# A change to a kernel

A Trainium2 kernel in raw Bass. Each change is traced through the code before it is run; then its result is given, and at the end why.

## The inputs

From the reference program:

~~~python
D_MODEL = 1024
BATCH = 1
SEQ = 512
DEPTH = 2
GRID_W = 64
CTX_LEN = 256
HEAD_DIM = 64
N_Q_HEADS = 8
N_KV_HEADS = 2
GQA_GROUP = N_Q_HEADS // N_KV_HEADS
ATTN_WIDTH = N_Q_HEADS * HEAD_DIM
KV_WIDTH = N_KV_HEADS * HEAD_DIM
CONV_GROUPS = 4
CONV_WIDTH = CONV_GROUPS * 64
CONV_K = 3
FOURIER_GROUPS = 4
FOURIER_GROUP_DIM = 64
FOURIER_WIDTH = FOURIER_GROUPS * FOURIER_GROUP_DIM
N_BRANCHES = 3
D_FF = 4 * D_MODEL
Q_BLOCK = 128
ROPE_THETA = 10000.0
ROPE_HALF = HEAD_DIM // 2
EPS = 1e-6
N_MOD = 6
OFF_B = 0
OFF_C = OFF_B + CONV_WIDTH
OFF_X = OFF_C + CONV_WIDTH
OFF_F = OFF_X + CONV_WIDTH
OFF_Q = OFF_F + FOURIER_WIDTH
OFF_K = OFF_Q + ATTN_WIDTH
OFF_V = OFF_K + KV_WIDTH
OFF_G = OFF_V + KV_WIDTH
IN_WIDTH = OFF_G + N_BRANCHES * D_MODEL
N_EVEN = (DEPTH + 1) // 2
N_ODD = DEPTH // 2
CONF_WIDTH = D_MODEL // 2
CONF_KERNEL = 31
LRU_WIDTH = D_MODEL // 2
LRU_HEADS = 8
LRU_HEAD_DIM = LRU_WIDTH // LRU_HEADS
LRU_CONV = 4
LRU_C = 8.0
AB_OUT = CONF_WIDTH + LRU_WIDTH
def setup_inputs(seed=0):
    out = dict(first_inputs(seed))
    for name, value in second_inputs(seed + 1).items():
        if name != "x":
            out[name + "_2"] = value
    return out
def setup_inputs(seed=0):
    import zlib
    import numpy as np
    out = dict(_drawn_inputs(seed))
    spreads = {}
    factors = {'ctx': 2.874,
     'g_q': 8.0,
     'g_k': 8.0,
     'conf_ln_b_2': 3.896,
     'lru_b_a_2': 22.341,
     'lru_b_x_2': 8.0}
    for name, (base, spread) in spreads.items():
        noise = np.random.default_rng([zlib.crc32(name.encode()), seed]).standard_normal(out[name].shape)
        drawn = base * np.exp(spread * noise) if base else spread * noise
        out[name] = __import__('jax').numpy.asarray(drawn.astype(out[name].dtype))
    for name, factor in factors.items():
        out[name] = (out[name] * factor).astype(out[name].dtype)
    return out
~~~

## The kernel

This version passes the check below. Parts that the changes do not touch are left out, as marked.

~~~python
from contextlib import ExitStack
import numpy as np
import concourse.bass as bass
from concourse import mybir
F32 = mybir.dt.float32
F32R = mybir.dt.float32r
ALU = mybir.AluOpType
ACT = mybir.ActivationFunctionType
AX_X = mybir.AxisListType.X
P = 128
D = 1024
KB = D // P
SEQ = 512
CTX = 256
DEPTH = 2
HEAD = 64
N_HEADS = 8
N_MOD = 6
# ... lines 19 to 21 left out
R = 4
TILE = KB * P
# ... lines 24 to 30 left out
HALF_GROUPS = {(0, "ctx"): (0, 8, 16), (0, "main"): (1, 0, 0), (1, "main"): (1, 0, 0)}
# ... lines 32 to 36 left out
    return max(n for n, (a, b, _) in enumerate(MOD_STEPS) if (a, b) == (i, k))
# ... lines 38 to 41 left out
M_ORDER = (6, 7, 0, 1, 2, 3, 4, 5)
# ... lines 43 to 46 left out
DVE_TAPS = (0,) + tuple(range(17, CONF_WIDTH))
PAD = 16
AB_GATE_TILE = (5, 7, 10, 12)
AB_LRU, AB_GELU, AB_TAPS, AB_TILES = 8, 13, 17, 25
# ... lines 51 to 65 stand in the diff
        ("c", 8), ("c_ctx", 8), ("b_mod0", 48), ("b_mod1", 48),
        ("g1_0", 8), ("g1_1", 8), ("g2_0", 8), ("g2_1", 8),
        ("w_conv0", 6), ("w_conv1", 6), ("gq0", 1), ("gq1", 1), ("gk0", 1), ("gk1", 1),
        ("pre_mix0", 8), ("pre_mix1", 8), ("post_mix0", 8), ("post_mix1", 8),
# ... lines 70 to 73 left out
    ):
        cols[name] = (at, n)
        at += n
    return cols, at
VCOL, N_VCOL = vector_columns()
def plan():
    steps, at = [], 0
    def add(kind, n, layer=0, stream="main"):
# ... lines 82 to 117 left out
def stream_tiles(w):
    out = []
    def cols(m, first, n):
        part = m[:, first:first + n * P].reshape(KB, P, n, P)
# ... lines 122 to 130 left out
    def mix(length):
        half, kts = length // 2, length // 2 // P
        k, rows = np.arange(half), []
        for parity in range(2):
            ang = 2 * np.pi * (np.outer(k, 2 * k + parity) % length) / length
            big = np.stack([np.cos(ang), -np.sin(ang)]) / np.sqrt(length)
            rows.append(big.astype(np.float32).reshape(2 * kts, P, half))
        rows = np.concatenate(rows).transpose(1, 0, 2).reshape(P, -1)
        for i in range(0, rows.shape[1], TILE):
            t = np.zeros((P, TILE), np.float32)
            part = rows[:, i:i + TILE]
# ... lines 142 to 154 stand in the diff
                out.append(np.concatenate(both).reshape(KB, P, P).transpose(1, 0, 2).reshape(P, TILE))
    def lru_gates():
        t = np.zeros((P, 2, 4, P), np.float32)
        for i, name in enumerate(("lru_w_a_2", "lru_w_x_2")):
# ... lines 159 to 161 left out
        return t.reshape(P, TILE)
    def ffn(gate, up, down):
        for first, n in FFN_GROUPS:
# ... lines 165 to 167 left out
            for m in range(KB):
                t = np.zeros((P, TILE), np.float32)
                part = down[first * P:(first + n) * P, m * P:(m + 1) * P]
                t[:, :n * P] = part.reshape(n, P, P).transpose(1, 0, 2).reshape(P, n * P)
                out.append(t)
    for kind, layer, stream, at in plan()[0]:
# ... lines 174 to 190 left out
        elif kind == "merge":
            cols(w["w_in"][layer], 14 * P + 2 * D, 8)
            for m in range(0, KB, 2):
                both = [w["w_attn_out"][layer][:, n * P:(n + 1) * P] for n in (m, m + 1)]
# ... lines 195 to 230 left out
            for h in range(1, 8):
                cols(w["ml_w_in_2"][0], D + h * P, 1)
                cols(w["ml_w_in_2"][0], 2 * D + (h - 1) * P, 1)
            cols(w["ml_w_in_2"][0], 2 * D + 7 * P, 1)
# ... lines 235 to 240 stand in the diff
    def put(name, v):
        at, n = VCOL[name]
        t[:, at:at + n] = np.asarray(v).reshape(n, P).T
    put("c", w["c"])
# ... lines 245 to 286 left out
class Counts:
    def __init__(self):
        self.n, self.i, self.per, self.at = {}, None, {}, {}
    def now(self, sem, more=0):
        n = self.n.get(id(sem), 0) + more
        if self.i is not None and id(sem) in self.per:
            return self.i * self.per[id(sem)] + n
        assert self.i is None or n - more == self.at.get(id(sem), 0), "a count that changes in a loop"
        return n
    def next(self, sem, n=1):
        self.n[id(sem)] = self.n.get(id(sem), 0) + n
        return self.now(sem)
    def enter(self, i, per):
        self.at = dict(self.n)
# ... lines 301 to 307 left out
def build(nc, ws, vecs, mats, ropes, x_in, ctx_in, bv_in, out, upto=None):
    steps, n_tiles = plan()
    if upto is not None:
        n_tiles = steps[upto][3]
        steps = steps[:upto]
    with ExitStack() as stack:
        def sb(name, shape, dt=F32):
            return stack.enter_context(nc.sbuf_tensor(name, shape, dt))
        def sem(name):
            return stack.enter_context(nc.semaphore(name))
        raw = sb("raw", [P, R, TILE])
        w_hi = sb("w_hi", [P, R, TILE], F32R)
        w_lo = sb("w_lo", [P, R, TILE], F32R)
        x = sb("x", [P, KB, SEQ])
        xc = sb("xc", [P, KB, CTX])
        h_hi = sb("h_hi", [P, KB, SEQ], F32R)
        h_lo = sb("h_lo", [P, KB, SEQ], F32R)
        y_hi = sb("y_hi", [P, KB, SEQ], F32R)
        y_lo = sb("y_lo", [P, KB, SEQ], F32R)
        z = sb("z", [P, 16, SEQ])
        kv = sb("kv", [P, 12, SEQ], F32R)
        scr = sb("scr", [P, 4, SEQ])
        vec = sb("vec", [P, N_VCOL])
        mat = sb("mat", [P, 4 * P])
        mod = sb("mod", [P, DEPTH, N_MOD * KB, 2])
        gain = sb("gain", [P, DEPTH, 2, 2, KB])
# ... lines 334 to 341 stand in the diff
        decay = sb("decay", [P, 4])
        unused_root = sb("unused_root", [P, 1])
        unused_exp = sb("unused_exp", [P, 1])
        ones_r = sb("ones_r", [P, P], F32R)
        ident_r = sb("ident_r", [P, P], F32R)
        head_pick = sb("head_pick", [P, P])
        v_bias = sb("v_bias", [P, 8])
        o_bias = sb("o_bias", [P, 8])
        half_b = sb("half_b", [P, 8])
        half_ba = sb("half_ba", [P, 4])
        half_bx = sb("half_bx", [P, 4])
        half_decay = sb("half_decay", [P, 4])
        bank = [stack.enter_context(nc.psum_tensor(f"bank{i}", [P, SEQ], F32)) for i in range(4, 8)]
        ring = stack.enter_context(nc.psum_tensor("ring", [P, R, SEQ], F32))
        ones, ident, head_ones, causal = (mat[:, i * P:(i + 1) * P] for i in range(4))
# ... lines 357 to 393 left out
        lo_ready = sem("lo_ready")
        consts = sem("constants_ready")
# ... lines 396 to 410 left out
        s_silu = sem("conditions_activated")
# ... lines 412 to 420 left out
        s_gate_read = sem("fill_read_by_scalar")
# ... lines 422 to 476 left out
        s_acc = sem("squares_summed")
# ... lines 478 to 482 left out
        s_first_cols = sem("first_mod_columns_ready")
        s_xc_sq = sem("ctx_squares_ready")
        s_first_shift = sem("first_shift_ready")
        s_x_sq = sem("x_squares_ready")
        s_x_added = sem("x_squares_added")
# ... lines 488 to 493 stand in the diff
        s_out = sem("stored")
        block = stack.enter_context(nc.Block())
        def length(stream):
            return SEQ if stream == "main" else CTX
        def x_of(stream):
            return x if stream == "main" else xc
        def first_row(i, half):
            return ring[:, 2 * i + half, :]
# ... lines 502 to 541 left out
        def gate_out(i):
            m, branch = M_ORDER[i // 2], i % 2
            return scr[:, m % 2, :] if branch else z[:, m, :]
        def attn_gate(m):
            return z[:, 12 + m if m < 4 else 4 + m, :]
        class Fill:
            def __init__(self, layer, stream, first, shares):
                self.first, self.T, self.layer, self.of = first, length(stream), layer, HALF_GROUPS[layer, stream][0]
                self.tiles = fill_tiles(layer, stream)
                self.job, self.reader, self.columns = [], [], {}
                n = {"act": 0, "dve": 0}
# ... lines 553 to 580 stand in the diff
                assert len(self.ends) == shares + 1
            def share(self, i):
                return [divmod(s, 8) for s in range(self.ends[i], self.ends[i + 1])]
# ... lines 584 to 590 stand in the diff
            pro, per = shares(stream)
            return Fill(layer, stream, first, pro + per * N_HEADS)
        def branch_read(fl, pair_):
# ... lines 594 to 601 stand in the diff
        def fill_bank(h, i):
            job = 1 + 3 * h + (0 if h == 7 else i)
            return bank[2][:, :] if job % 2 else ring[:, 3, :]
        def turned_bank(h):
# ... lines 606 to 634 left out
        def grouped(eng, n, first, body, C, per=None, size=R):
# ... lines 636 to 651 left out
        def at(ap, block, off):
# ... lines 653 to 656 left out
        def _(sp):
            sp.dma_start(vec[:, :], vecs).then_inc(s_vec, 16)
            for t in range(FIRST):
                if t in FIRST_IN_RING:
                    sp.wait_ge(s_first, FIRST_IN_RING[t] + 1)
                sp.dma_start(first_tile(t), ws[t]).then_inc(s_first_in[t], 16)
                if t == R - 1:
                    sp.dma_start(mat[:, :], mats).then_inc(s_mat, 16)
                if t == 2 * R - 2:
                    sp.dma_start(xc[:, :, :], ctx_in.rearrange("(k p) t -> p k t", p=P)).then_inc(s_ctx, 16)
                    sp.dma_start(bias_rows, bv_in.rearrange("o (h p) -> (o h) p", p=P)).then_inc(s_bv, 16)
            for u, t in enumerate((0, *FIRST_IN_RING)):
# ... lines 669 to 674 stand in the diff
            def loads(a, b):
                with sp.Fori(0, (b - a) // R, 1) as i:
                    for u in range(R):
                        sp.wait_ge(w_ready, i * R + (a + u - R + 1))
                        sp.dma_start(raw[:, u, :], ws[bass.ds(i * R + (a + u), 1)].rearrange("o p n -> (o p) n"))\
                            .then_inc(loaded[u], 16)
            def mod_load(tile):
                if tile >= MOD_BUFFERS:
                    sp.wait_ge(s_mod_read, mod_last(*divmod(tile - MOD_BUFFERS, KB)) + 1)
                sp.dma_start(mod_weights(tile), ws[n_tiles + tile]).then_inc(s_mod_in[tile % MOD_BUFFERS], 16)
# ... lines 685 to 697 left out
            for k in range(KB):
                sp.wait_ge(s_x, 3 * KB + k + 1)
                sp.dma_start(out[k * P:(k + 1) * P, :], x[:, k, :]).then_inc(s_out, 16)
            sp.wait_ge(s_out, 16 * KB)
        @block.scalar
        def _(act):
            C = Counts()
            def split(c, off=0):
# ... lines 706 to 710 left out
                nc.scalar.activation(w_hi[:, t % R, :], raw[:, t % R, :], ACT.Copy).then_inc(w_hi_ready, 1)
            def done(c, off=0):
                act.wait_ge(tile_done, off + (c + 1 + R))
# ... lines 714 to 726 left out
            def upper(n, src, dst, bias=None):
                for k in range(n):
                    act.wait_ge(t_ready, C.next(t_ready))
                    if bias is None:
                        nc.scalar.activation(dst(k), src(k), ACT.Copy).then_inc(hi_ready, 1)
# ... lines 732 to 756 left out
            def ab(first):
# ... lines 758 to 762 left out
                def recurrent_upper(b):
                    act.wait_ge(s_rec, b + 1)
                    nc.scalar.activation(y_hi[:, 4 + b, :], xv[:, b, :], ACT.Copy).then_inc(s_rec_hi, 1)
                def value(n, b):
                    tile(n, z[:, b, :], ACT.Identity, half_b[:, b:b + 1], 0.5)
                def gate(n, b):
                    tile(n, z[:, 4 + b, :], ACT.Tanh, half_b[:, 4 + b:5 + b], 0.5)
                def conv_input_upper(b):
                    act.wait_ge(s_ci, b + 1)
                    nc.scalar.activation(cin_hi[:, b, PAD:], z[:, b, :], ACT.Copy).then_inc(s_ci_hi, 1)
# ... lines 773 to 807 left out
                def lru_upper(b):
                    act.wait_ge(s_lru, b + 1)
                    nc.scalar.activation(y_hi[:, 4 + b, :], xv[:, b, :], ACT.Copy).then_inc(s_lru_hi, 1)
# ... lines 811 to 855 left out
                for b in range(4):
                    act.wait_ge(s_ln, b + 1)
                    nc.scalar.activation(y_hi[:, b, :], z[:, 4 + b, :], ACT.Silu, bias=v("ln_b", b)).then_inc(act_own, 1)
                    C.next(act_own)
                    nc.scalar.activation(z[:, 4 + b, :], z[:, 4 + b, :], ACT.Silu, bias=v("ln_b", b)).then_inc(s_conf_hi, 1)
            def mix_out(layer, first):
                for u in range(KB):
# ... lines 863 to 869 left out
                    nc.scalar.activation(z[:, u, :], ring[:, c % R, :], ACT.Copy).then_inc(evac, 1)
                split(first + KB)
            def residual_parts(i, first, gain):
                begun(first)
                for k in range(KB):
                    act.wait_ge(s_x, C.next(s_x))
                    nc.scalar.activation(h_hi[:, k, :], x[:, k, :], ACT.Copy, scale=v(gain, k)).then_inc(hi_ready, 1)
# ... lines 877 to 879 left out
                for u in range(4):
# ... lines 881 to 883 left out
                    nc.scalar.activation(first_raw(u), ring[:, c % R, :], ACT.Copy).then_inc(post, 1)
                act.wait_ge(ss_ready, C.next(ss_ready))
                column_roots(SEQ)
            def ffn(layer, first):
# ... lines 888 to 891 left out
                nc.scalar.activation(h_rstd, bank[0][:, :], ACT.Copy).then_inc(s_h_rstd, 1)
                split(first + 6)
                for m in range(2):
                    act.wait_ge(s_scaled, scaled_before[i] + m + 1)
                    nc.scalar.activation(scr[:, m, :], scr[:, m, :], ACT.Silu).then_inc(evac, 1)
                for u in range(4, FFN_TILES):
# ... lines 898 to 905 left out
                    nc.scalar.activation(g, g, ACT.Silu).then_inc(evac, 1)
            def query_key_parts(h, first=0, last=4):
# ... lines 908 to 912 left out
                for o, src, scale in parts[first:last]:
                    nc.scalar.activation(o, src, ACT.Copy, scale=scale).then_inc(s_qk_hi, 1)
# ... lines 915 to 930 left out
            def ml_in(first):
# ... lines 932 to 935 left out
                nc.scalar.activation(h_rstd, bank[0][:, :], ACT.Copy).then_inc(s_h_rstd, 1)
                split(first + 5)
                f_rows = slice(32, 40)
                rows = [scr[f_rows, n, :] for n in range(2)]
# ... lines 940 to 956 left out
                nc.scalar.activation(rows[1], rows[1], ACT.Ln, bias=mat[f_rows, 0:1]).then_inc(s_act, 1)
# ... lines 958 to 986 left out
            def step(ins):
                ins.then_inc(act_own, 1)
                act.wait_ge(act_own, C.next(act_own))
            def mlstm(first):
                prod0 = C.now(s_prod)
                def upper_part(n):
# ... lines 993 to 997 left out
                    nc.scalar.activation(kv[:, 8 + 2 * (k % 2), j], scr[:, 2 + k % 2, j], ACT.Copy).then_inc(s_prod_hi, 1)
# ... lines 999 to 1011 left out
                def fill(h, n):
# ... lines 1013 to 1020 left out
                    if t % 2 or h == 7:
                        nc.scalar.activation(z[:, 8 + h, :], fill_bank(h, 1), ACT.Tanh, bias=o_bias[:, h:h + 1],
                                             scale=0.5).then_inc(s_gate_read, 1)
                    else:
                        nc.scalar.activation(z[:, 15, :], fill_bank(h, 0), ACT.Identity, bias=v_bias[:, h + 1:h + 2])\
                            .then_inc(s_gate_read, 1)
# ... lines 1027 to 1064 left out
                for h in range(N_HEADS):
                    act.wait_ge(s_normed, h + 1)
                    nc.scalar.activation(y_hi[:, h, :], head_out(h), ACT.Copy).then_inc(hi_ready, 1)
# ... lines 1068 to 1083 left out
            def first_mod(first):
                def row(i):
                    act.wait_ge(s_first, KB * (2 - i))
                    nc.scalar.activation(first_rows(i)[:, 0, :], first_row(i, 0), ACT.Copy).then_inc(s_first_rows, 1)
                act.wait_ge(s_ctx, 16)
                for k in range(KB):
                    nc.scalar.activation(xc_squares[:, k * CTX:(k + 1) * CTX], xc[:, k, :], ACT.Square).then_inc(s_xc_sq, 1)
# ... lines 1091 to 1102 left out
            def v_tile(stream, c):
# ... lines 1104 to 1106 left out
                nc.scalar.activation(z[:, 13, :T], bank[2][:, :T], ACT.Copy).then_inc(evac, 1)
            def v_upper(stream):
# ... lines 1109 to 1111 left out
                nc.scalar.activation(v_hi[:, kt:kt + T // P, :, 0:HEAD].rearrange("p k g d -> p (k g) d"),
                                     bank[3][:, :T].rearrange("p (k d) -> p k d", d=HEAD),
                                     ACT.Copy).then_inc(hi_ready, 1)
            def head_tile(layer, stream, c, n, ss0):
# ... lines 1116 to 1122 left out
                nc.scalar.activation(z[:, b, :T], ring[:, c % R, :T], ACT.Copy, scale=g).then_inc(evac, 1)
            def head_roots(n, T, ss0, rot0=None):
# ... lines 1125 to 1129 left out
                nc.scalar.activation(scr[:, 0, :w * HEAD].rearrange("p (g d) -> p g d", d=HEAD),
                                     head_rstd(n, w).rearrange("p (g o) -> p g o", o=1).to_broadcast([P, w, HEAD]),
                                     ACT.Copy).then_inc(s_head_rows, 1)
# ... lines 1133 to 1140 left out
            def front(layer, stream, first):
                T, nf = length(stream), mix_tiles(stream)
                def z_tile(c, block):
                    split(c)
                    done(c)
                    nc.scalar.activation(z[:, block, :T], ring[:, c % R, :T], ACT.Copy).then_inc(evac, 1)
# ... lines 1147 to 1156 left out
                for tt in range(T // P):
                    nc.scalar.activation(y_hi[:, 4 + tt, :], bank[tt][:, :], ACT.Copy).then_inc(hi_ready, 1)
# ... lines 1159 to 1183 left out
            def attention(layer, stream, first):
# ... lines 1185 to 1188 left out
                def fill(i):
                    for t, k in fl.share(i):
                        (kind, n), c = fl.tiles[t], first + t
# ... lines 1192 to 1195 left out
                        if kind == "gate":
                            done(c)
                            if n % 2 and n >= 4:
                                act.wait_ge(s_fill_read, read0 + branch_read(fl, n // 4 - 1))
                            if n == 4:
                                act.wait_ge(s_free, C.next(s_free))
# ... lines 1202 to 1211 stand in the diff
                    r, ps = h % 4 * 32, bank[2 + h % 2]
                    nc.scalar.activation(z[s, Z_Q + b, :T], ps[0:HEAD, :T], ACT.Copy).then_inc(s_on, 1)
                    nc.scalar.activation(scr[r:r + 1, 2 + h // 4, :T], ps[HEAD:HEAD + 1, :T], ACT.Copy)\
                        .then_inc(s_on, 1)
                def shift(h):
                    act.wait_ge(s_mrow, C.next(s_mrow))
                    act.wait_ge(s_q, C.next(s_q, 2))
                    nc.scalar.activation(y_lo[SHIFT:SHIFT + 1, 6 + h % 2, :T], bank[2 + h % 2][0:1, :T], ACT.Copy,
# ... lines 1220 to 1283 left out
            def merge(layer, stream, first):
                T = length(stream)
                def gate(m):
# ... lines 1287 to 1298 left out
                for j in range(4):
                    split(first + KB + j)
                    for m in (2 * j, 2 * j + 1):
                        act.wait_ge(t_ready, C.next(t_ready))
                        nc.scalar.activation(h_hi[:, m, :T], z[:, m, :T], ACT.Copy, scale=0.5).then_inc(hi_ready, 1)
# ... lines 1304 to 1321 left out
            def kv_norm1(first):
# ... lines 1323 to 1327 left out
                nc.scalar.activation(ctx_k_square, ring[:, first % R, :CTX], ACT.Square).then_inc(sq_ready, 1)
                nc.scalar.activation(z[:, CTX_K, :CTX], ring[:, first % R, :CTX], ACT.Copy, scale=v("gk1")).then_inc(evac, 1)
                norm(1, "main", first, 0)
                done(first + 1)
                nc.scalar.activation(z[:, 13, :CTX], ring[:, (first + 1) % R, :CTX], ACT.Copy).then_inc(evac, 1)
                split(first + 1)
            def kv_tail():
                head_roots(0, CTX, C.now(ss_ready))
                v_upper("ctx")
                C.next(ss_ready)
            act.sem_inc(w_hi_ready, FIRST)
            act.wait_ge(s_vec, 16)
# ... lines 1340 to 1346 stand in the diff
            for n, (kind, layer, stream, first) in enumerate(steps):
                if kind == "mod":
                    first_mod(first + FIRST)
                elif kind == "x_roots":
# ... lines 1351 to 1386 left out
        def _(pe):
# ... lines 1388 to 1433 left out
            def x_spread():
                pe.wait_ge(s_x_rstd, 1)
                for tt in range(SEQ // P):
                    m = nc.tensor.matmul(bank[3][:, tt * P:(tt + 1) * P], first_main[:, tt:tt + 1].to_broadcast([P, P]),
                                         ident, start=True, stop=True)
                m.then_inc(s_x_spread, 1)
            def column_sums(T, is_summed, at_block, done=ss_ready):
                for k in range(1 if is_summed else KB):
                    if is_summed:
                        pe.wait_ge(s_acc, C.next(s_acc))
# ... lines 1444 to 1449 left out
                    m.then_inc(done, 1)
            def spread_rstd(T, spread):
                pe.wait_ge(s_rstd, C.next(s_rstd))
                for tt in range(T // P):
                    m = nc.tensor.matmul(spread[:, tt * P:(tt + 1) * P], rstd_cols[:, tt:tt + 1].to_broadcast([P, P]),
                                         ident, start=True, stop=True)
# ... lines 1456 to 1458 left out
            def first_mod():
                def columns(i):
# ... lines 1461 to 1464 left out
                    m.then_inc(s_first_cols, 1)
                pe.wait_ge(s_silu, 1)
                for t in range(FIRST):
                    i, k = 1 - t // KB, t % KB
                    pe.wait_ge(s_first_in[t], 16)
                    quad = slice(32 * (k % 4), 32 * (k % 4) + 32)
                    for half in range(2):
                        m = nc.tensor.matmul(first_row(i, half)[quad, :], c_wide[:, k, :],
                                             first_tile(t)[:, half * SEQ:(half + 1) * SEQ], start=k < 4, stop=k >= 4)
                    m.then_inc(s_first, 1)
                    if t == KB + 2:
                        pe.wait_ge(s_mat, 16)
                        pe.wait_ge(consts, 2)
                        pe.wait_ge(s_bv, 16)
                        column_sums(CTX, True, 0)
                        C.next(root_ready, CTX // P)
                        nc.tensor.matmul(bias_columns, bias_rows, ident[0:8, 0:8], start=True, stop=True)
                    if t == KB + 3:
                        columns(1)
                    if t == KB + 4:
                        spread_rstd(CTX, bank[0])
                columns(0)
                pe.wait_ge(lo_ready, C.next(lo_ready))
            def x_sums():
                pe.wait_ge(s_x_added, KB)
                for tt in range(4):
                    m = nc.tensor.matmul(bank[3][:, tt:tt + 1], x_total[:, tt // 2, tt % 2 * P:(tt % 2 + 1) * P],
                                         ones[:, 0:1], start=True, stop=True)
                m.then_inc(s_x_sum, 1)
            def v_turned(stream, at_post):
                T = length(stream)
                pe.wait_ge(post, at_post)
                for tt in range(T // P):
                    s = slice(tt * P, (tt + 1) * P)
                    m = nc.tensor.matmul(bank[3][:, s], z[:, 13, s], ident, start=True, stop=True)
# ... lines 1500 to 1535 left out
            def front(layer, stream, first):
# ... lines 1537 to 1561 left out
                half, nkt = T // 2, T // 2 // P
# ... lines 1563 to 1601 left out
            def attention(layer, stream, first):
# ... lines 1603 to 1612 left out
                def bank_free(job):
                    if job >= 2:
                        by, n = fl.reader[job - 2]
                        if by == "act":
                            pe.wait_ge(s_gate_read, act0 + n)
                        else:
                            pe.wait_ge(s_fill_read, dve0 + n)
                def fill(i):
                    for t, k in fl.share(i):
                        (kind, n), c, job = fl.tiles[t], first + t, fl.job[t]
                        if k == 0:
                            pe.wait_ge(w_ready, c + 1)
                        if kind == "gate":
# ... lines 1626 to 1632 stand in the diff
                                bank_free(job + k // 2)
                            b = (0, 1, 2, 3)[k % 4]
                            m = three(fl.bank(job + k // 2), *w(c, k), y_hi[:, b, :T], y_lo[:, b, :T],
# ... lines 1636 to 1657 stand in the diff
                    if qt == 0:
                        pe.wait_ge(s_q, C.next(s_q, 2))
                    n = C.next(s_score) - score0
                    if n > slots:
                        pe.wait_ge(s_max, max0 + n - slots)
                    q = slice(qt * P, (qt + 1) * P)
# ... lines 1664 to 1690 left out
                def values(h, n):
                    g = h // 4
                    k = C.next(s_p)
                    pe.wait_ge(s_p, k)
                    b = 4 + (k - 1) % 2
                    m = three(bank[2 + h % 2][:, :T], v_hi[:, kts[n], g, :], v_lo[:, kts[n], g, :],
                              y_hi[:, b, :T], y_lo[:, b, :T], n == 0, n == len(kts) - 1)
                    m.then_inc(s_pv, 1)
# ... lines 1699 to 1817 left out
            def ab(first):
# ... lines 1819 to 1880 left out
                for tt in range(4):
                    m = nc.tensor.matmul(bank[2][:, tt * P:(tt + 1) * P], rstd_cols[:, tt:tt + 1].to_broadcast([P, P]),
                                         ident, start=True, stop=True)
# ... lines 1884 to 1891 left out
            def last_norm(first, spread):
                keep_warm(first, WARM_POST[0])
                for part in range(2):
                    pe.wait_ge(s_acc, C.next(s_acc))
# ... lines 1896 to 1936 left out
            def deferred_spread():
                pe.wait_ge(s_rstd, C.next(s_rstd))
                for tt in range(4):
                    m = nc.tensor.matmul(bank[0][:, tt * P:(tt + 1) * P], rstd_cols[:, tt:tt + 1].to_broadcast([P, P]),
                                         ident, start=True, stop=True)
# ... lines 1942 to 1975 left out
            def mlstm(first):
# ... lines 1977 to 1979 left out
                def v_turned(h):
                    if h:
                        pe.wait_ge(s_gate_read, gate0 + 2 * h - 1)
# ... lines 1983 to 1986 left out
                def fill(h, steps):
                    for s in steps:
                        t, k = 2 * h + s // 8, s % 8
                        c, gate = first + t, t % 2 or h == 7
                        if k == 0:
                            pe.wait_ge(w_ready, c + 1)
                            if h == 7:
                                pe.wait_ge(s_gate_read, gate0 + 14)
                            elif gate:
                                pe.wait_ge(s_fill_read, fill0 + h + 1)
                            elif h:
                                pe.wait_ge(s_gate_read, gate0 + 2 * h)
# ... lines 1999 to 2015 left out
                def values(h, n):
                    k = C.next(s_p)
                    pe.wait_ge(s_prod_hi, k - p0)
                    pe.wait_ge(s_p, k)
                    if n == 0:
                        pe.wait_ge(s_fill_read, fill0 + h + 1)
                    if n == 0 and h:
                        pe.wait_ge(s_on, C.next(s_on))
                        pe.wait_ge(s_gated, h)
                        pe.wait_ge(s_den, h)
                    b = 8 + 2 * ((k - p0 - 1) % 2)
                    vb, vc = 2 * n + h // 4, slice(h % 4 * P, (h % 4 + 1) * P)
                    j = slice(n * P, SEQ)
                    three(ring[:, 2, j], h_hi[:, vb, vc], h_lo[:, vb, vc], kv[:, b, j], kv[:, b + 1, j], n == 0, n == 3)
                    nc.tensor.matmul(bank[3][0:32, j], ones_r[:, 0:32], kv[:, b, j], start=n == 0, stop=False)
                    nc.tensor.matmul(bank[3][0:32, j], ones_r[:, 0:32], kv[:, b + 1, j], start=False, stop=n == 3)\
                        .then_inc(s_pv, 1)
                def total(h):
# ... lines 2034 to 2146 left out
        def _(dve):
            C = Counts()
            def step(ins, sem=dve_own):
                ins.then_inc(sem, 1)
                dve.wait_ge(sem, C.next(sem))
# ... lines 2152 to 2157 left out
            def done(c, off=0):
                dve.wait_ge(tile_done, off + (c + 1 + R))
            def f(ap):
                return ap.bitcast(F32)
            def lower_w(c, off=0):
# ... lines 2163 to 2167 left out
                nc.vector.tensor_tensor(w_lo[:, u, :], raw[:, u, :], f(w_hi[:, u, :]), ALU.subtract).then_inc(w_ready, 1)
# ... lines 2169 to 2177 left out
            def both(src, hi, lo):
                step(nc.vector.tensor_copy(hi, src))
                step(nc.vector.tensor_tensor(lo, src, f(hi), ALU.subtract), lo_ready)
# ... lines 2181 to 2226 left out
            def add_squares(src, T, start=False, at_block=2):
                total = scr[:, at_block, :T]
# ... lines 2229 to 2233 left out
            def squares_done():
                dve.sem_inc(s_acc, 1)
# ... lines 2236 to 2246 left out
            def first_added(i):
                dve.wait_ge(s_first_cols, 2 - i)
# ... lines 2249 to 2391 left out
            def attention(layer, stream, first):
# ... lines 2393 to 2398 left out
                def fill(i):
                    for t, k in fl.share(i):
# ... lines 2401 to 2403 left out
                        if kind == "branch" and k % 2:
                            m, branch = M_ORDER[2 * n + k // 4], k // 2 % 2
# ... lines 2406 to 2409 left out
                            dve.wait_ge(s_gate_read, gate0 + gate_read(fl, 4 * n + k // 2))
# ... lines 2411 to 2426 left out
                def maxima(h, qt):
# ... lines 2428 to 2431 left out
                    nc.vector.reduce_max(mx[:, h % 2, qt:qt + 1], view[:, 0:n_kt * P], AX_X).then_inc(s_max, 1)
# ... lines 2433 to 2455 left out
                for h in range(N_HEADS):
# ... lines 2457 to 2481 left out
                    if h == N_HEADS - 2:
                        dve.sem_inc(post, len(fl.tiles) - R + 1)
# ... lines 2484 to 2496 left out
                dve.sem_inc(post, R - 1 if main else len(fl.tiles))
# ... lines 2498 to 2554 left out
            def ff(layer, stream, first):
                T = length(stream)
                def mod_step(u):
# ... lines 2558 to 2573 left out
                    if u == 50:
                        dve.wait_ge(root_ready, C.now(root_ready))
                        nc.vector.reciprocal(rstd_cols[:, :CTX // P], first_roots("ctx")[:, :CTX // P]).then_inc(s_rstd, 1)
# ... lines 2577 to 2972 left out
            def mlstm(first):
                prod0 = C.now(s_prod)
                def weights(h, n):
# ... lines 2976 to 2988 left out
                def numerator(h):
                    dve.wait_ge(s_pv, C.next(s_pv, 4))
                    dve.wait_ge(s_thr, C.next(s_thr, 16))
                    total = bank[3][one_row, :]
# ... lines 2993 to 2995 left out
                    dve.wait_ge(s_gate_read, gate0 + (2 * h + 2 if h < 7 else 15))
# ... lines 2997 to 3064 left out
            step(nc.vector.memset(c_wide[:, :, :], 0.0))
            step(nc.vector.memset(eps[:, :], EPS), consts)
            step(nc.vector.memset(f(k_one[HEAD:SHIFT, :, :]), 0.0))
# ... lines 3068 to 3079 stand in the diff
                step(nc.vector.tensor_tensor(head_pick[:, g * HEAD:(g + 1) * HEAD],
                                             ident[:, 32 * g:32 * g + 1].to_broadcast([P, HEAD]),
                                             ident[:, HEAD + 32 * g:HEAD + 32 * g + 1].to_broadcast([P, HEAD]), ALU.add))
            dve.wait_ge(s_vec, 16)
            dve.wait_ge(s_lam, 1)
            lam = vec[:, VCOL["lru_lam"][0]:VCOL["lru_lam"][0] + 4]
# ... lines 3086 to 3102 left out
            for kind, layer, stream, first in steps:
# ... lines 3104 to 3108 left out
                elif kind == "norm1" and (layer, stream) == (0, "ctx"):
                    dve.wait_ge(root_ready, C.next(root_ready, CTX // P))
# ... lines 3111 to 3151 left out
        "ws": stream_tiles(w), "vecs": vector_table(w), "mats": mats, "ropes": ropes,
# ... lines 3153 to 3165 left out
~~~

## The check

Each version is built for the chip and then run in the instruction-level simulator with its race detector on. The run must end, and the outputs must be finite and agree with the reference within bounds. A version can fail by a data race, a semaphore race, a deadlock, NaN or inf, wrong values, a read of memory that it has not written, or a refusal by the build. The simulator fills memory that was never written with NaN and refuses most reads of bytes that still belong to an earlier tile. The race detector takes semaphore waits and drains, with what follows from them, as order. Queue order serves between TensorE's matmuls and transposes, except in the row-tile case below; on another engine it does not order a compute instruction's write after an earlier compute instruction's read, whatever the distance. It also counts as data races, when nothing orders them, two engines on one PSUM bank and 32-partition quadrant, reads included; two matmuls from different row tiles of one tiling mode into one bank and quadrant; and two Pool instructions in which different Q7 cores both read or both write the same 16 partitions, the cores being counted from each operand's start partition. A wait on an engine's compute instruction covers its earlier compute instructions. Most reads of SBUF or PSUM bytes last written under another tensor's name are refused, padding included.

## Change 1, to the kernel above

~~~diff
--- before.py
+++ after.py
@@ -51,15 +51,15 @@
 def mix_tiles(stream):
     return 2 if stream == "main" else 1
 def fill_tiles(layer, stream):
-    of, g0, n = HALF_GROUPS[layer, stream]
     out = []
     for i in range(16):
         out.append(("gate", i))
-        for g in range(g0 + n * i // 16, g0 + n * (i + 1) // 16):
-            out += [("mod", 2 * g), ("mod", 2 * g + 1)]
         if i % 4 == 3:
             out.append(("branch", i // 4))
     return out
+def mod_pairs(layer, stream):
+    _, g0, n = HALF_GROUPS[layer, stream]
+    return [range(g0 + n * i // 16, g0 + n * (i + 1) // 16) for i in range(16)]
 def vector_columns():
     cols, at = {}, 0
     for name, n in (
@@ -142,13 +142,10 @@
             t[:, :part.shape[1]] = part
             out.append(t)
     def fill(layer, stream):
-        w_in, of = w["w_in"][layer], HALF_GROUPS[layer, stream][0]
+        w_in = w["w_in"][layer]
         for kind, i in fill_tiles(layer, stream):
             if kind == "gate":
                 cols(w_in, 14 * P + i % 2 * D + M_ORDER[i // 2] * P, 1)
-            elif kind == "mod":
-                part = w["w_mod"][of][i % 2 * 512:(i % 2 + 1) * 512, i // 2 * 256:(i // 2 + 1) * 256]
-                out.append(part.reshape(4, P, 256).transpose(1, 0, 2).reshape(P, TILE))
             else:
                 both = [np.concatenate([w["w_conv_out"][layer], w["w_four_out"][layer]])[:, m * P:(m + 1) * P]
                         for m in M_ORDER[2 * i:2 * i + 2]]
@@ -235,6 +232,11 @@
     for i in range(N_MOD):
         for k in range(KB):
             out.append(w["w_mod"][1][k * P:(k + 1) * P, i * D:(i + 1) * D])
+    for pairs in mod_pairs(0, "ctx"):
+        for g in pairs:
+            for half in range(2):
+                part = w["w_mod"][0][half * 512:(half + 1) * 512, g * 256:(g + 1) * 256]
+                out.append(part.reshape(4, P, 256).transpose(1, 0, 2).reshape(P, TILE))
     return np.ascontiguousarray(np.stack(out), dtype=np.float32)
 def vector_table(w):
     t = np.zeros((P, N_VCOL), np.float32)
@@ -334,8 +336,6 @@
         c_act = sb("c_act", [P, 16])
         c_wide = scr[:, 1, CTX:].rearrange("p (k c) -> p k c", k=KB)
         quad_pair = sb("quad_pair", [P, 2])
-        c_parts = sb("c_parts", [P, KB, 4], F32R)
-        pair = sb("pair", [4, 2])
         mx = sb("mx", [P, 2, 4], F32R)
         small = sb("small", [P, 64])
         eps = sb("eps", [P, 1])
@@ -488,6 +488,8 @@
         s_x_sum = sem("x_squares_summed")
         s_x_root = sem("x_roots_ready")
         s_mod_cols = sem("mod_columns_ready")
+        s_pair_in = [sem(f"mod_pair_half_loaded{o}") for o in range(2)]
+        s_pair_done = sem("mod_pair_multiplied")
         s_mod_in = [sem(f"mod_weights_loaded{i}") for i in range(MOD_BUFFERS)]
         s_mod_read = sem("mod_weights_used")
         s_chunk_sum = sem("mod_products_summed")
@@ -553,28 +555,29 @@
                 def job(by):
                     n[by] += 1
                     self.reader.append((by, n[by]))
-                due = None
+                due, self.pairs = None, {}
                 for t, (kind, i) in enumerate(self.tiles):
-                    if kind != "mod" or i % 2 == 0:
-                        self.job.append(len(self.reader))
-                        for _ in range(4 if kind == "branch" else 1):
-                            job("dve" if kind == "branch" else "act")
-                    else:
-                        self.job.append(self.job[-1])
+                    self.job.append(len(self.reader))
+                    for _ in range(4 if kind == "branch" else 1):
+                        job("dve" if kind == "branch" else "act")
                     if due is not None and (kind == "gate" or t == len(self.tiles) - 1):
                         self.columns[t] = (due, len(self.reader))
                         job("dve")
                         due = None
-                    if kind == "mod" and i % 2:
-                        due = i // 2
+                    if kind == "gate":
+                        for g in mod_pairs(layer, stream)[i]:
+                            assert due is None
+                            self.pairs[t] = (g, len(self.pairs), len(self.reader))
+                            job("act")
+                            due = g
                 assert due is None
                 self.n_act, self.n_dve = n["act"], n["dve"]
-                cost = {"gate": 8 * 3 * self.T, "branch": 8 * 3 * self.T, "mod": 8 * 256}
-                total = sum(cost[kind] for kind, _ in self.tiles)
+                cost = [8 * 3 * self.T + (8 * 384 if t in self.pairs else 0) for t in range(len(self.tiles))]
+                total = sum(cost)
                 self.ends, at = [0], 0
-                for t, (kind, _) in enumerate(self.tiles):
+                for t in range(len(self.tiles)):
                     for k in range(8):
-                        at += cost[kind] / 8
+                        at += cost[t] / 8
                         while len(self.ends) < shares and at >= total * len(self.ends) / shares:
                             self.ends.append(8 * t + k + 1)
                 self.ends.append(8 * len(self.tiles))
@@ -584,7 +587,7 @@
             def bank(self, job):
                 return ring[:, 2 + job % 2, :self.T]
             def rows(self, half):
-                return z[0:4, 15, half % 2 * 256:(half % 2 + 1) * 256]
+                return z[:, 15, half % 2 * 256:(half % 2 + 1) * 256]
         def shares(stream):
             return (5, 7) if stream == "main" else (3, 3)
         def fill_of(layer, stream, first):
@@ -594,8 +597,14 @@
             t = fl.tiles.index(("branch", pair_))
             return fl.reader[fl.job[t] + 3][1]
         def rows_read(fl, half):
-            t = fl.tiles.index(("mod", 2 * half))
-            return fl.reader[fl.job[t]][1]
+            return next(fl.reader[job][1] for g, _, job in fl.pairs.values() if g == half)
+        def pair_weights(kb):
+            return z[:, 6 + kb, CTX:]
+        def pair_load(eng, n):
+            a = n_tiles + N_MOD * KB + 2 * n
+            for o in range(2):
+                eng.dma_start(z[:, 6 + 4 * o:10 + 4 * o, CTX:], ws[a + o].rearrange("p (q n) -> p q n", q=4))\
+                    .then_inc(s_pair_in[o], 16)
         def gate_read(fl, i):
             t = fl.tiles.index(("gate", i))
             return fl.reader[fl.job[t]][1]
@@ -669,6 +678,9 @@
                 sp.wait_ge(s_first, t + 1)
                 sp.dma_start(raw[:, u, :], ws[FIRST + u]).then_inc(loaded[u], 16)
             sp.dma_start(x[:, :, :], x_in.rearrange("(k p) t -> p k t", p=P)).then_inc(s_in, 16)
+            sp.wait_ge(s_acc, 1)
+            sp.wait_ge(s_first_cols, 2)
+            pair_load(sp, 0)
             def load(t, at_index, after):
                 sp.wait_ge(w_ready, after)
                 sp.dma_start(raw[:, t % R, :], at_index).then_inc(loaded[t % R], 16)
@@ -1202,10 +1214,12 @@
                             nc.scalar.activation(gate_out(n)[:, :T], fl.bank(fl.job[t])[:, :], ACT.Tanh,
                                                  scale=0.5)\
                                 .then_inc(s_gate_read, 1)
-                        elif kind == "mod" and n % 2:
-                            done(c)
-                            nc.scalar.activation(fl.rows(n // 2), fl.bank(fl.job[t])[0:4, 0:256],
-                                                 ACT.Copy).then_inc(s_gate_read, 1)
+                        if t in fl.pairs:
+                            g, i, job = fl.pairs[t]
+                            act.wait_ge(s_pair_done, i + 1)
+                            nc.scalar.activation(fl.rows(g), fl.bank(job)[:, 0:256], ACT.Copy).then_inc(s_gate_read, 1)
+                            if i + 1 < len(fl.pairs):
+                                pair_load(act, i + 1)
                 def unnormed(h):
                     b, s = h // 2, slice(h % 2 * HEAD, (h % 2 + 1) * HEAD)
                     act.wait_ge(s_pv, pv0 + (h + 1) * n_kt)
@@ -1340,7 +1354,7 @@
             act.wait_ge(consts, 1)
             nc.scalar.activation(c_wide[:, :, 0:2], vec[:, 0:16].rearrange("p (s k) -> p k s", s=2), ACT.Silu)\
                 .then_inc(s_silu, 1)
-            nc.scalar.activation(c_act[:, :], vec[:, 0:16], ACT.Silu).then_inc(s_silu, 1)
+            nc.scalar.activation(c_act[:, :], vec[:, 0:16], ACT.Silu)
             lam = vec[:, VCOL["lru_lam"][0]:VCOL["lru_lam"][0] + 4]
             step(nc.scalar.activation(small[:, 0:4], lam, ACT.Abs))
             nc.scalar.activation(small[:, 4:8], small[:, 0:4], ACT.Exp, scale=-1.0).then_inc(s_lam, 1)
@@ -1626,7 +1640,7 @@
                             if k == 0:
                                 bank_free(job)
                             m = three(fl.bank(job), *w(c, k), h_hi[:, k, :T], h_lo[:, k, :T], k == 0, k == 7)
-                        elif kind == "branch":
+                        else:
                             if (n, k) == (0, 0):
                                 pe.wait_ge(lo_ready, y_four + 2)
                             if k % 2 == 0:
@@ -1636,22 +1650,27 @@
                                       k % 2 == 0, k % 2 == 1)
                             if k in (1, 3, 5):
                                 m.then_inc(s_part, 1)
-                        else:
-                            if (n % 2, k) == (0, 0):
-                                bank_free(job)
-                            weights = (w_hi, w_lo)[k % 2][:, c % R, k // 2 * 256:(k // 2 + 1) * 256]
-                            m = nc.tensor.matmul(fl.bank(job)[0:4, 0:256], c_parts[:, n % 2 * 4 + k // 2, :], weights,
-                                                 start=(n % 2, k) == (0, 0), stop=(n % 2, k) == (1, 7))
                         if k == 7:
                             m.then_inc(tile_done, 1)
                             if t in fl.columns:
                                 columns(*fl.columns[t])
+                            if t in fl.pairs:
+                                mod_pair(*fl.pairs[t])
+                def mod_pair(g, i, job):
+                    bank_free(job)
+                    for kb in range(KB):
+                        if kb % 4 == 0:
+                            pe.wait_ge(s_pair_in[kb // 4], 16 * (i + 1))
+                        quad = slice(kb % 4 * 32, kb % 4 * 32 + 32)
+                        m = nc.tensor.matmul(fl.bank(job)[quad, 0:256], c_wide[:, kb, :], pair_weights(kb),
+                                             start=kb < 4, stop=kb >= 4)
+                    m.then_inc(s_pair_done, 1)
                 def columns(half, job):
                     bank_free(job)
                     pe.wait_ge(s_gate_read, act0 + rows_read(fl, half))
                     for j in range(2):
                         m = nc.tensor.matmul(fl.bank(job)[:, 2 * j:2 * j + 2], fl.rows(half)[:, j * P:(j + 1) * P],
-                                             pair[:, :], start=True, stop=True)
+                                             quad_pair[:, :], start=True, stop=True)
                     m.then_inc(s_mod_cols, 1)
                 def scores(h, qt):
                     g, s = h // 4, 6 + h % 2
@@ -3068,12 +3087,9 @@
             step(nc.vector.memset(f(k_one[SHIFT:SHIFT + 1, :, :]), 1.0))
             step(nc.vector.memset(f(v_hi[:, :, :, HEAD:P]), 1.0))
             step(nc.vector.memset(f(v_lo[:, :, :, HEAD:P]), 0.0))
-            dve.wait_ge(s_silu, 2)
-            c_in = c_act[:, :].rearrange("p (s k) -> p k s", s=2)
-            both(c_in, c_parts[:, :, 0:2], c_parts[:, :, 2:4])
             dve.wait_ge(s_mat, 16)
-            step(nc.vector.tensor_reduce(quad_pair[:, :], ident.rearrange("p (j c) -> p c j", j=4)[:, 0:2, :], AX_X, ALU.add))
-            step(nc.vector.tensor_tensor(pair[:, :], ident[0:4, 0:2], ident[0:4, 2:4], ALU.add), consts)
+            step(nc.vector.tensor_reduce(quad_pair[:, :], ident.rearrange("p (j c) -> p c j", j=4)[:, 0:2, :], AX_X, ALU.add),
+                 consts)
             step(nc.vector.tensor_copy(ones_r[:, :], ones))
             step(nc.vector.tensor_copy(ident_r[:, :], ident))
             for g in range(2):
~~~

### Trace

1. The hunks, in order.
- `fill_tiles` loses its "mod" tiles and `mod_pairs` is new.
- `stream_tiles` moves that data behind the 48 layer-1 mod tiles.
- SBUF tensors `c_parts` and `pair` are gone.
- Semaphores `s_pair_in[0..1]` and `s_pair_done` are new.
- `Fill` renumbers jobs, readers, columns, pairs and costs.
- `rows` widens from 4 to 128 partitions of `z[:, 15]`.
- `pair_weights` and `pair_load` touch z blocks 6..13, columns 256..511.
- SP issues load 0 after `s_acc` and `s_first_cols`.
- ACT copies a pair result and issues the next load.
- The `c_act` SiLU loses its `s_silu` increment.
- PE gets `mod_pair`, and `columns` uses `quad_pair`.
- DVE setup loses the `s_silu` wait, the `both(...)` and the `pair` build. `quad_pair` now signals `consts`.

2. Host indices. `mod_pairs(0, "ctx")` has g0=8, n=16, so there is one g per gate: 8 at i=0, 15 at i=7, 23 at i=15. The other fills have n=0. Load n reads `ws[n_tiles + 48 + 2n + o]`. The host appends after `N_MOD * KB` = 48 tiles, two halves per g. Half o, part q holds k-block 4o+q and lands in z block 6+4o+q. `pair_weights(kb)` reads block 6+kb, which matches. Each tile is 4*256 = 1024 columns, equal to TILE.

3. Fill tiles number 16+4 = 20 instead of 52. Both are multiples of R=4, so the grouping of w loads stays even. Whether the hidden plan takes `len(fill_tiles(...))` is left out.

4. Jobs. Tile 0 (gate 0) has job 0, and pair g=8 takes job 1 with reader act. Tile 1 (gate 1) is job 2, columns of g=8 is job 3 with reader dve, and pair g=9 is job 4. For the last trip, gate 15 is tile 18 with columns of g=22, then pair g=23. The branch tile at t=19 is the last tile, so `t == len(self.tiles) - 1` gives columns of g=23. PE runs `columns` before `mod_pair`, the same order as the numbering. ACT copies gate then pair, matching the reader order.

5. Does the quadrant matmul give the right numbers? `c_wide` is [P, 8, 32], with 2 live columns and 30 zero ones. kb 0..3 start quadrants 0..3, and kb 4..7 add. The Trainium skill (PSUM) puts a zero region at bank × written quadrant, so the four starts do not disturb each other. All writes have K=128, hence one row tile with different column tiles. `quad_pair[p, c]` is 1 where p%32 == c, so `columns` sums the quadrants into 2 columns. K=128 and N=2 are legal, and every partition of `rows` was written by the ACT copy.

6. Is `c_wide` still intact in the ctx attention? It lies in scr block 1, columns 256..511. Printed ctx users of scr block 1 stop at `:T` = 256, such as `gate_out(n)[:, :T]`. The `x_total` storage and the x-squares code are left out, so this stays unproved either way. The same holds for other users of `z[4:, 15]`.

7. Loads. SP waits `s_first_cols` 2. Load i+1 is issued by ACT after `act.wait_ge(s_pair_done, i + 1)`, set by the last matmul of pair i, which itself waited both `s_pair_in` at 16*(i+1). The old reads are therefore finished, and one DMA per semaphore is in flight. At i=0 PE waits 16, at i=7 128, at i=15 256, reached by 16 loads. An ACT-issued DMA is allowed.

8. Does `c_act` still have an order to its reader? Its SiLU is followed on ACT by the `s_lam` increment, and DVE has `dve.wait_ge(s_lam, 1)`. A wait on an engine's compute instruction covers its earlier compute instructions, so this closes. PE needs only `pe.wait_ge(s_silu, 1)`, still supplied by the `c_wide` SiLU.

9. `consts` gets 1 from `eps` and 1 from `quad_pair`. PE waits `consts` 2, so the count is unchanged.

10. The removed `both(c_in, ...)` is the remaining place. Its definition ends `step(nc.vector.tensor_tensor(lo, src, f(hi), ALU.subtract), lo_ready)`, so it raised `lo_ready` by 1 in DVE setup. Which wait belonged to it? PE keeps its own `Counts`, so it must account for that increment itself. The printed PE `first_mod` ends with `columns(0)` and then `pe.wait_ge(lo_ready, C.next(lo_ready))`. It is the only printed `lo_ready` wait there, and none of the preceding matmuls needs a lower part. Its value is 1, exactly the `c_parts` increment that the old mod matmuls relied on. No hunk touches that line.

11. Following the counts: before, setup gives 1, PE waits 1, then the first norm's eight lower parts are 2..9 on both sides. After, DVE's first norm makes 1..8. PE takes the first of them to leave `first_mod`, since norm1 ctx on DVE already has its sums and both column sets. PE then asks for 2..9 for the eight blocks. The ninth increment must come from later DVE work, which needs front matmul results PE has not issued. DVE's own `C` starts at 0 and its self-waits still pass, so it hides nothing. Even if some wait were fed by later work, the last one asks for one more than the total. A hidden `lo_ready` increment in DVE's "mod" step could match the wait, but then the old setup increment would need a different PE wait, and none is printed.

12. Weighing. The pair arithmetic, job order, DMA buffering and `consts` close. The survival of `c_wide` and z block 15 in hidden code is open, but would be met later. The `lo_ready` surplus on PE is met on every schedule in the first front. The forecast is that PE stalls on `lo_ready` and the other engines stop behind it.

Verdict before the run: it deadlocks (chance of passing: 14 in 100).

### Result

The version deadlocked.

~~~text
DeadlockException: Deadlock detected!
simulate(): machine quiescent with 18 timeline(s) still parked — deadlock:
  Core 0: DVE waits for ACT, ACT waits for PE, PE waits for DVE.
  The program has branches, so an instruction said to be still to come may never run.
  Core 0: DVE is stuck at I-19449 (EventSemaphore, just before kernel.py:2338): evac (Sem113) is 0 and must be >= 1. ACT I-482 (Activation, kernel.py:1158) would add 1, but ACT is stuck at it; 175 more instructions would add to it.
  Core 0: ACT is stuck at I-482 (Activation, kernel.py:1158): tile_done (Sem111) is 20 and must be >= 21. PE I-4514 (Matmult, kernel.py:1406) would add 1, but comes 2 instructions after I-4512, where PE is s
~~~

## Trying a fix

Steps 10 and 11 found it. ACT needs `tile_done` 21, which is `c + 1 + R` with c = 16; the 20 there and DVE's `evac` 0 show that tile unfinished. PE stops at I-4512, two instructions before its last matmul; the cut hides the semaphore, likely `lo_ready` at 9.

~~~diff
--- before.py
+++ after.py
@@ -1499,5 +1499,4 @@
                         spread_rstd(CTX, bank[0])
                 columns(0)
-                pe.wait_ge(lo_ready, C.next(lo_ready))
             def x_sums():
                 pe.wait_ge(s_x_added, KB)
~~~

PE's count of `lo_ready` now starts at 0, as DVE's does, so the eight blocks of the first norm ask for 1 to 8 and later counts taken from `C` shift alike. The matmuls of `first_mod` read no lower part and keep their waits. What stays open is whether left-out code overwrites `c_wide`, the pair weights' columns in z or `rows` in z block 15 before the context attention reads them; the deadlock would have hidden that. Chance of passing: 73 in 100.

The patched version passed the check.

The run confirms that the surplus PE wait was the fault, and that `c_wide`, the pair weights and `rows` hold to their readers in the simulator; the patched version was not run on a chip. It does not by itself show the semaphore and threshold at I-4512, which the try marked as likely. The patch cures the fault by removing a wait whose data is gone. It gives up no overlap and no part of the change.

## Why change 1 failed

Waits are absolute counts kept separately per engine, as the `Counts` class and each engine's `C` show. An increment removed on one engine therefore has to leave the other engine's count too. Before the change, `both(c_in, ...)` on DVE and the wait after `columns(0)` on PE formed a pair: the wait ordered the first reads of `c_parts` and kept both counts level. A chip would hang too, because the threshold cannot be met there either.

The trace in hindsight. The forecast was right. Step 10 decided it by pairing the removed `both(...)` with the surviving PE wait; step 11 gave the count, resting partly on unprinted norm code, and the message fits it. Before that tile, 20 - 4 = 16 tiles are counted, which agrees with the FIRST tiles of `first_mod`, two groups of KB = 8. The doubts of step 6 about `c_wide` and z block 15, and of step 3 about the plan, are settled for the simulator by the patched version, which has the same lines there.

To carry over. When a change removes a semaphore increment, including one inside a helper call, find each wait that counted it, and recount every later absolute threshold that depends on it.
